# A change to a kernel

A Trainium2 kernel in Tile. Each change is traced through the code before it is run; then its result is given, and at the end why.

## The inputs

From the reference program:

~~~python
D_MODEL = 2048
BATCH = 1
SEQ = 256
DEPTH = 1
POOL_WIDTH = D_MODEL // 2
POOL_WINDOWS = (2, 4, 8, 16)
POOL_GROUPS = len(POOL_WINDOWS)
POOL_GROUP_DIM = POOL_WIDTH // POOL_GROUPS
SB_HEAD_DIM = 128
SB_HEADS = (D_MODEL // 2) // SB_HEAD_DIM
SB_WIDTH = SB_HEADS * SB_HEAD_DIM
N_BRANCHES = 2
IN_WIDTH = POOL_WIDTH + 3 * SB_WIDTH + N_BRANCHES * D_MODEL
D_FF = 4 * D_MODEL
Q_BLOCK = 128
N_MOD = 6
EPS = 1e-6
DEPTH_2 = 2
N_MIXERS = 3
HEAD_DIM = 64
ROPE_DIM = HEAD_DIM // 4
ROPE_THETA = 500000.0
NORM_EPS = 1e-5
A_HEADS = D_MODEL // HEAD_DIM
A_KV_HEADS = A_HEADS // 8
A_GROUP = A_HEADS // A_KV_HEADS
A_WIDTH = A_HEADS * HEAD_DIM
A_KV_WIDTH = A_KV_HEADS * HEAD_DIM
A_IN = 2 * A_WIDTH + 2 * A_KV_WIDTH
A_WINDOW = 128
A_QBLOCK = 128
B_HEADS = D_MODEL // HEAD_DIM
B_KV_GROUPS = 4
B_GROUP = B_HEADS // B_KV_GROUPS
B_WIDTH = B_HEADS * HEAD_DIM
B_KV_WIDTH = B_KV_GROUPS * HEAD_DIM
B_N_BRANCH = 3
B_IN = 2 * B_WIDTH + 6 * B_KV_WIDTH + B_N_BRANCH * B_HEADS
def setup_inputs(seed=0):
    out = dict(first_inputs(seed))
    for name, value in second_inputs(seed + 1).items():
        if name != "x":
            out[name + "_2"] = value
    return out
def setup_inputs(seed=0):
    import zlib
    import numpy as np
    out = dict(_drawn_inputs(seed))
    spreads = {}
    factors = {'norm1_w': 5.214,
     'q_norm_w': 8.0,
     'k_norm_w': 8.0,
     'pool_scale': 3.714,
     'norm_w_2': 8.0,
     'final_norm_w_2': 7.83,
     'a_sinks_2': 4.588,
     'b_cmp_k_pos_2': 8.0,
     'b_cmp_v_pos_2': 16.175}
    for name, (base, spread) in spreads.items():
        noise = np.random.default_rng([zlib.crc32(name.encode()), seed]).standard_normal(out[name].shape)
        drawn = base * np.exp(spread * noise) if base else spread * noise
        out[name] = __import__('jax').numpy.asarray(drawn.astype(out[name].dtype))
    for name, factor in factors.items():
        out[name] = (out[name] * factor).astype(out[name].dtype)
    return out
~~~

## The kernel

This version passes the check below. Parts that the changes do not touch are left out, as marked.

~~~python
import math
from contextlib import ExitStack
import numpy as np
import concourse.bass as bass
import concourse.tile as tile
from concourse import mybir
from concourse._compat import with_exitstack
F32 = mybir.dt.float32
F32R = mybir.dt.float32r
I32 = mybir.dt.int32
AF = mybir.ActivationFunctionType
OP = mybir.AluOpType
AX = mybir.AxisListType
S = 256
D = 2048
KT = 16
BIG = 1.0e30
SET_EXP_TANH = 0
SET_LN_EXP = 6
SET_SIN = 9
class Stream:
    RAW, PARTS, AHEAD = 4, 4, 3
    def __init__(self, nc, pool, items):
        self.nc, self.pool, self.items = nc, pool, items
        self.loaded = self.split = self.used = self.ready = 0
        self.parts = {}
        self.raws = {}
    def _tile(self, tag, dt, bufs):
        return self.pool.tile([128, 1024], dt, tag=tag, name=tag, bufs=bufs)
    def _load(self):
        while self.loaded < len(self.items) and self.loaded - self.split < self.RAW:
            key, ap, (a, b), kind = self.items[self.loaded]
            t = self._tile("raw", F32, self.RAW)
            self.nc.sync.dma_start(t[:, : a * b].rearrange("p (a b) -> p a b", a=a), ap)
            self.raws[self.loaded] = t
            self.loaded += 1
    def fill(self):
        self._load()
        while self.split < self.loaded:
            key, ap, (a, b), kind = self.items[self.split]
            if kind is None and self.ready >= self.AHEAD:
                break
            t = self.raws.pop(self.split)
            n = a * b
            if kind is None:
                h = self._tile("hi", F32R, self.PARTS)
                l = self._tile("lo", F32R, self.PARTS)
                self.nc.scalar.activation(h[:, :n], t[:, :n], AF.Copy)
                self.nc.vector.tensor_sub(l[:, :n], t[:, :n], h[:, :n].bitcast(F32))
                self.parts[self.split] = [v[:, :n].rearrange("p (a b) -> p a b", a=a) for v in (h, l)]
                self.ready += 1
            else:
                kind(key, t[:, :n].rearrange("p (a b) -> p a b", a=a))
            self.split += 1
            self._load()
    def next(self, key):
        self.fill()
        while self.items[self.used][3] is not None:
            self.used += 1
        i = self.used
        assert self.items[i][0] == key, (self.items[i][0], key)
        self.used += 1
        self.ready -= 1
        return self.parts.pop(i)
@with_exitstack
def block_kernel(ctx, tc, x, c, w_ada, b_ada, norm1_w, w_in, q_norm_w, k_norm_w, w_pool, pool_scale, w_a_up,
# ... lines 67 to 69 left out
    con = ctx.enter_context(tc.tile_pool(name="con", bufs=1))
    strm = ctx.enter_context(tc.tile_pool(name="strm", bufs=1))
    bigp = ctx.enter_context(tc.tile_pool(name="bigp", bufs=8))
    wk = ctx.enter_context(tc.tile_pool(name="wk", bufs=1))
    ps = ctx.enter_context(tc.tile_pool(name="ps", bufs=1, space=bass.MemoryType.PSUM))
    dram = ctx.enter_context(tc.tile_pool(name="dram", bufs=1, space=bass.MemoryType.DRAM))
    if MANUAL:
        ctx.enter_context(tc.manual_schedule())
    def b16(name, dt=F32R):
        return bigp.tile([128, 4096], dt, tag="b16", name=name)
    def w2(name, dt=F32, n=512):
        t = wk.tile([128, 512], dt, tag="w2", name=name, bufs=8)
        return t[:, :n]
    def small(name, n, dt=F32):
        t = wk.tile([128, 64], dt, tag="s1", name=name, bufs=8)
        return t[:, :n]
    def const(name, n, dt=F32):
        return con.tile([128, n], dt, name=name)
    def mmb(name="mm"):
        return ps.tile([128, 512], F32, tag="mm", name=name, bufs=2)
    def trb(name="tr"):
        return ps.tile([128, 512], F32, tag="tr", name=name, bufs=2)
    def pvb(name="pv"):
        return ps.tile([128, 512], F32, tag="pv", name=name, bufs=1)
    sc3 = ps.tile([128, 3, 512], F32, tag="sc", name="sc3", bufs=1)
    def act_set(i):
        nc.scalar.add_instruction(mybir.InstLoadActFuncSet(
            name=nc.get_next_instruction_name(), act_func_set_id=i, engine=mybir.EngineType.Activation,
            ins=[], outs=[]))
    act = nc.scalar.activation
    dve = nc.vector
    def mm(o, l, r, start=False, stop=False):
        nc.tensor.matmul(o, l, r, start=start, stop=stop, skip_group_check=True)
    def mm3(o, lh, ll, rh, rl, start=False, stop=False):
        mm(o, lh, rh, start=start)
        mm(o, lh, rl)
        mm(o, ll, rh, stop=stop)
    def f(ap):
        return ap.bitcast(F32)
    def split(h, l, src):
        act(h, src, AF.Copy)
        dve.tensor_sub(l, src, f(h))
    def show(name, ap):
        if dbg is not None:
            dbg(nc, name, ap)
    items = []
    def wblock(key, w, r0, nk, c0, nc_, kind=None):
        items.append((key, w[r0 * 128:(r0 + nk) * 128, c0:c0 + nc_].rearrange("(k p) n -> p k n", p=128),
                      (nk, nc_), kind))
    def wgroup(key, w, c0, width, nk=KT, r0=0):
        kb = 1024 // width
        k = 0
        while k < nk:
            m = min(kb, nk - k)
            wblock(key, w, r0 + k, m, c0, width)
            k += m
    wada, win = w_ada[0], w_in[0]
    acc4 = con.tile([128, 1024], F32, name="acc4")
    cc = {}
    ada_late = []
    def ada0(key, t):
        _, vec, st, q = key
        if q == 0 and vec == 0:
            cc["acc0", st] = acc4[:, (st % 2) * 512:(st % 2 + 1) * 512]
        acc = cc["acc0", st][:, vec * 256:(vec + 1) * 256]
        for i in range(4):
            k = q * 4 + i
            col = cc["c"][:, k:k + 1]
            if k == 0:
                dve.tensor_scalar(acc, t[:, i, :], col, None, op0=OP.mult)
            else:
                dve.scalar_tensor_tensor(acc, t[:, i, :], col, acc, op0=OP.mult, op1=OP.add)
    def ada1(key, t):
        _, vec, grp, q = key
        acc = acc4[:, (grp % 2) * 512:(grp % 2 + 1) * 512]
        for i in range(2):
            k = q * 2 + i
            col = cc["c"][:, k:k + 1]
            if k == 0:
                dve.tensor_scalar(acc, t[:, i, :], col, None, op0=OP.mult)
            else:
                dve.scalar_tensor_tensor(acc, t[:, i, :], col, acc, op0=OP.mult, op1=OP.add)
        if q == 7:
            ada_row(vec, grp, acc)
    for vec in (2, 4, 3, 5):
        for grp in range(4):
            for q in range(8):
                c0 = vec * D + grp * 512
                ada_late.append((("ada", vec, grp, q),
                                 wada[q * 256:(q + 1) * 256, c0:c0 + 512].rearrange("(k p) n -> p k n", p=128),
                                 (2, 512), ada1))
    for st in range(8):
        for vec in (0, 1):
            for q in range(4):
                wblock(("ada0", vec, st, q), wada, q * 4, 4, vec * D + st * 256, 256, ada0)
        for g in range(3):
            wblock(("s0", st, g), win, st * 2, 2, 1024 + 512 * g, 512)
    main = []
    lead = len(items)
    for g in range(2):
        wgroup(("k", g), win, 2560 + 256 * g, 256)
    for g in range(4):
        wgroup(("u", g), win, 256 * g, 256)
    for g in range(4):
        wgroup(("v", g), win, 3072 + 256 * g, 256)
    for g in range(2):
        items.append((("wp", g), w_pool[0, 2 * g:2 * g + 2].rearrange("g (k p) e -> p (g k) e", p=128), (4, 256), None))
    for g in range(8):
        wgroup(("aup", g), w_a_up[0], 256 * g, 256, nk=8)
    for g in range(8):
        wgroup(("ga", g), win, 4096 + 256 * g, 256)
    for g in range(8):
        wgroup(("gb", g), win, 6144 + 256 * g, 256)
        wgroup(("bup", g), w_b_up[0], 256 * g, 256, nk=8)
    for g in range(8):
        wgroup(("wo", g), w_o[0], 256 * g, 256)
    mark = len(items)
    def ff1_items(ch):
        for g in range(8):
            wgroup(("ff1", ch, g), w_ff1[0], ch * 2048 + 256 * g, 256)
    def ff2_items(ch):
        for g in range(8):
            wgroup(("ff2", ch, g), w_ff2[0], 256 * g, 256, r0=ch * 16)
# ... lines 193 to 221 left out
    for g in range(8):
        wgroup(("Bo", g), b_w_out[0], 256 * g, 256)
    def weave(seq, extra, ratio):
        res, owed, e = [], 0.0, 0
        for it in seq:
            res.append(it)
            owed += ratio
            while owed >= 1.0 and e < len(extra):
                res.append(extra[e])
                e += 1
                owed -= 1.0
        return res, extra[e:]
    part1, rest = weave(items[lead:mark - 8], ada_late[:96], 0.62)
    assert not rest, len(rest)
    part2, rest = weave(items[mark:ffend], ada_late[96:], 0.8)
    assert not rest
    items[lead:ffend] = part1 + items[mark - 8:mark] + part2
    st = Stream(nc, strm, items)
    ident = const("ident", 128)
    identr = const("identr", 128, F32R)
    onesf = const("onesf", 128)
    onesr = const("onesr", 32, F32R)
    nonesr = const("nonesr", 128, F32R)
# ... lines 245 to 248 left out
    def rows(ap, n):
        return ap.rearrange("o (k p) -> (o k) p", p=128)
# ... lines 251 to 259 left out
    nc.scalar.dma_start(rows_b[74:90], vc_pos[0].rearrange("(j r) d -> j (r d)", r=2))
    xtok = b16("xtok", F32)
    xt3 = xtok.rearrange("p (t d) -> p t d", t=2)
    for t in range(2):
        nc.sync.dma_start(xt3[:, t, :], x[0, t * 128:(t + 1) * 128, :])
    posi = const("posi", 2, I32)
    nc.scalar.dma_start(posi, positions[0].rearrange("(t p) -> p t", p=128))
    nsink = const("nsink", 32)
    nc.scalar.dma_start(nsink, bass.AP(tensor=a_sinks.tensor, offset=a_sinks.offset, ap=[[0, 128], [1, 32]]))
    gp = nc.gpsimd
    gp.memset(onesf, 1.0)
    gp.memset(ident, 0.0)
    gp.affine_select(out=ident, in_=ident, compare_op=OP.not_equal, fill=1.0, base=0, pattern=[[-1, 128]],
                     channel_multiplier=1)
    for i, v in enumerate((1e-6, 1e-5, 1.0, 0.0)):
        gp.memset(epsc[:, i:i + 1], v)
    dve.tensor_copy(identr, ident)
# ... lines 277 to 289 left out
    sbneg = wk.tile([128, 512], F32R, tag="sqa", name="sbneg", bufs=1)
# ... lines 291 to 309 left out
    half = 8
# ... lines 311 to 327 left out
    for part in (6.0, 0.28125, c3, 2 * math.pi - 6.28125 - c3):
# ... lines 329 to 344 left out
    bada = cola[:, 16:112]
    n1c, n2c = cola[:, 112:128], colb[:, 0:16]
    nac, nbc = colb[:, 16:32], colb[:, 32:48]
    pscol, qnc, knc = colb[:, 48:56], colb[:, 56:57], colb[:, 57:58]
# ... lines 349 to 356 left out
    act_set(SET_LN_EXP)
    def rsqrt(dst, sums, scale, eps_i, tmp, tmp2):
        eps = epsc[:, eps_i:eps_i + 1]
        act(dst, sums, AF.Ln, bias=eps, scale=scale)
        dve.tensor_scalar(tmp, sums, scale, (1e-6, 1e-5)[eps_i], op0=OP.mult, op1=OP.add)
        act(dst, dst, AF.Exp, scale=-0.5)
        dve.tensor_mul(tmp2, dst, dst)
        dve.scalar_tensor_tensor(tmp, tmp2, -0.5, tmp, op0=OP.mult, op1=OP.mult)
        dve.scalar_tensor_tensor(dst, tmp, 1.5, dst, op0=OP.add, op1=OP.mult)
    def to_row_bc(dst, col2):
        p = trb()
        for t in range(2):
            nc.tensor.matmul(p[:, t * 128:(t + 1) * 128], col2[:, t:t + 1].to_broadcast([128, 128]), ident,
                             start=True, stop=True)
        act(dst, p[:, 0:256], AF.Copy)
    ssq = small("ssq", 2)
    junk = b16("junk", F32)
    for t in range(2):
        act(junk[:, t * 2048:(t + 1) * 2048], xt3[:, t, :], AF.Square, accum_out=ssq[:, t:t + 1])
    r1 = small("r1", 2)
    rsqrt(r1, ssq, 1.0 / D, 0, small("ta", 2), small("tb", 2))
    rbc = const("rbc", 256)
    to_row_bc(rbc, r1)
    xT = b16("xT", F32).rearrange("p (k t) -> p k t", k=16)
    for q in range(8):
        p = trb()
        p4 = p.rearrange("p (k t) -> p k t", k=2)
        for i in range(2):
            for t in range(2):
                nc.tensor.transpose(p4[:, i, t * 128:(t + 1) * 128], xt3[:, t, (2 * q + i) * 128:(2 * q + i + 1) * 128],
                                    ident)
        act(xT[:, 2 * q:2 * q + 2, :], p4, AF.Copy)
    xsp = dram.tile([128, 4096], F32, name="xsp")
    gp.dma_start(xsp, xT.rearrange("p k t -> p (k t)"))
    XH = b16("XH").rearrange("p (k t) -> p k t", k=16)
    XL = b16("XL").rearrange("p (k t) -> p k t", k=16)
    modc = const("modc", 96)
    def modulate(kt, src, acol, shcol, H, L):
        t = w2("mt", n=256)
        dve.scalar_tensor_tensor(t, src, acol, rbc, op0=OP.mult, op1=OP.mult)
        act(H[:, kt, :], t, AF.Identity, bias=shcol)
        dve.scalar_tensor_tensor(L[:, kt, :], t, shcol, f(H[:, kt, :]), op0=OP.add, op1=OP.subtract)
    acc6 = [mmb("a0"), mmb("a1"), sc3[:, 0, :], sc3[:, 1, :], sc3[:, 2, :], pvb("a5")]
    acc6 = [a.rearrange("p (j t) -> p j t", j=2) for a in acc6]
    for s in range(8):
        st.fill()
        blocks = [None] * 3
        p = None
        for g in range(3):
            WH, WL = st.next(("s0", s, g))
            if g == 0:
                p = trb("modp")
                a = cc.pop(("acc0", s))
                for i in range(4):
                    nc.tensor.matmul(p[:, i:i + 1], a[:, i * 128:(i + 1) * 128], onesf[:, 0:1], start=True, stop=True)
                k0 = 2 * s
                dve.tensor_add(modc[:, k0:k0 + 2], p[:, 0:2], bada[:, k0:k0 + 2])
                dve.scalar_tensor_tensor(modc[:, 16 + k0:18 + k0], p[:, 2:4], 1.0, bada[:, 16 + k0:18 + k0],
                                         op0=OP.add, op1=OP.add)
                dve.tensor_mul(modc[:, 16 + k0:18 + k0], modc[:, 16 + k0:18 + k0], n1c[:, k0:k0 + 2])
                for i in range(2):
                    kt = k0 + i
                    modulate(kt, xT[:, kt, :], modc[:, 16 + kt:17 + kt], modc[:, kt:kt + 1], XH, XL)
            for i in range(2):
                kt = 2 * s + i
                for j in range(4):
                    o = acc6[2 * g + j // 2][:, j % 2, :]
                    w = slice(j * 128, (j + 1) * 128)
                    mm3(o, WH[:, i, w], WL[:, i, w], XH[:, kt, :], XL[:, kt, :],
                        start=(kt == 0 and j % 2 == 0), stop=(kt == 15))
    show("XH", XH)
    show("XL", XL)
    if stop == "start":
        return
    def gemm_w(key, nk, H, L, evac, width=256, k0=0):
        o = mmb().rearrange("p (j t) -> p j t", j=2)
        kb = 1024 // width
        for b in range(0, nk, kb):
            WH, WL = st.next(key)
            for i in range(kb):
                kt = b + i
                for j in range(2):
                    w = slice(j * 128, (j + 1) * 128)
                    mm3(o[:, j, :], WH[:, i, w], WL[:, i, w], H[:, k0 + kt, :], L[:, k0 + kt, :],
                        start=(kt == 0 and j == 0), stop=(kt == nk - 1))
            if b + kb >= nk:
                evac(o)
            yield
    def gemm_a(key, H, L, evac, width=256, odd=False, ko=0):
# ... lines 446 to 450 left out
        kb = 1024 // width
        b = 0
        while b < KT:
            WH, WL = st.next(key)
# ... lines 455 to 469 left out
        def __init__(self):
            self.q = []
            self.debt = 0.0
        def add(self, g):
            self.q.append(g)
        def step(self, n=1.0):
            self.debt += n
            while self.q and self.debt >= 1.0:
                self.debt -= 1.0
                try:
                    next(self.q[0])
                except StopIteration:
                    self.q.pop(0)
                    self.debt += 1.0
            if not self.q:
                self.debt = 0.0
        def drain(self):
            while self.q:
                self.step(1.0)
    side = Side()
    def run(gen, rate=1.0):
        for _ in gen:
            side.step(rate)
    modrows = dram.tile([64, 128], F32, name="modrows")
    slot = {2: 0, 4: 1, 3: 2, 5: 3}
    def ada_row(vec, grp, acc):
        h = w2("adh", F32R)
        l = w2("adl", F32R)
        split(h, l, acc)
        p = trb("adr")
        mm(p[0:32, :], onesr, h, start=True)
        mm(p[0:32, :], onesr, l, stop=True)
        row = w2("adrow")
        act(row[0:1, :], p[0:1, :], AF.Copy)
        k = slot[vec] * 16 + grp * 4
        gp.dma_start(modrows[k:k + 4, :].rearrange("(o k) p -> o (k p)", o=1), row[0:1, :])
    def ada_cols(vec):
        r = w2("adc", n=128)
        k = slot[vec] * 16
        gp.dma_start(r[0:16], modrows[k:k + 16, :])
        p = trb("adt")
        nc.tensor.transpose(p[:, 0:16], r[0:16], ident[0:16, 0:16])
        dve.tensor_add(modc[:, vec * 16:(vec + 1) * 16], p[:, 0:16], bada[:, vec * 16:(vec + 1) * 16])
        return modc[:, vec * 16:(vec + 1) * 16]
    qT = b16("qT").rearrange("p (h s t) -> p h s t", h=8, s=2)
    kT = b16("kT").rearrange("p (h s t) -> p h s t", h=8, s=2)
    def head_norm(o, dst, h, wcol):
        o = o.rearrange("p j t -> p (j t)")
        raw, sq = w2("hraw"), w2("hsq")
        act(raw, o, AF.Copy)
        act(sq, o, AF.Square)
        p = trb("hn")
        nc.tensor.matmul(p, onesf, sq, start=True, stop=True)
        r = w2("hr")
        rsqrt(r, p, 1.0 / 128, 0, sq, (t2 := w2("ht")))
        dve.scalar_tensor_tensor(raw, raw, wcol, r, op0=OP.mult, op1=OP.mult)
        v = raw.rearrange("p (j t) -> p j t", j=2)
        split(dst[:, h:h + 2, 0, :], dst[:, h:h + 2, 1, :], v)
    for i in range(4):
        head_norm(acc6[i], qT, 2 * i, qnc)
    for i in range(2):
        head_norm(acc6[4 + i], kT, 2 * i, knc)
    for g in range(2):
        run(gemm_w(("k", g), KT, XH, XL, lambda o, g=g: head_norm(o, kT, 4 + 2 * g, knc)))
    show("qT", qT)
    show("kT", kT)
    mixf = b16("mix").rearrange("p (s k t) -> p s k t", s=2, k=8)
    invc = sbk[:, 3072:3136]
    for g, w in enumerate((2, 4, 8, 16)):
        for t in range(w - 1):
            gp.memset(invc[:, g * 16 + t:g * 16 + t + 1], 1.0 / (t + 1))
# ... lines 541 to 545 left out
    def pool_evac(o, g):
        w = (2, 4, 8, 16)[g]
        u = pads[0]
        act(u[:, :, 16:], o, AF.Copy)
        a = u
        for l in range(g + 1):
            b = pads[1 + l % 2]
            dve.tensor_add(b[:, :, 16:], a[:, :, 16:], a[:, :, 16 - 2 ** l:272 - 2 ** l])
            a = b
        p = w2("pooled").rearrange("p (j t) -> p j t", j=2)
        dve.scalar_tensor_tensor(p[:, :, w - 1:], a[:, :, 15 + w:], 1.0 / w, u[:, :, 15 + w:], op0=OP.mult,
                                 op1=OP.subtract)
        for j in range(2):
            dve.tensor_mul(p[:, j, 0:w - 1], a[:, j, 16:15 + w], invc[:, g * 16:g * 16 + w - 1])
        dve.tensor_sub(p[:, :, 0:w - 1], p[:, :, 0:w - 1], u[:, :, 16:15 + w])
        h = mixf[:, 0, 2 * g:2 * g + 2, :]
        l = mixf[:, 1, 2 * g:2 * g + 2, :]
        split(h, l, p)
    for g in range(4):
        run(gemm_w(("u", g), KT, XH, XL, lambda o, g=g: pool_evac(o, g)))
    show("mixf", mixf)
    vt = b16("vt").rearrange("p (s t c) -> p s t c", s=2, t=2)
    def v_evac(o, g):
        for t in range(2):
            c = slice(g * 256, (g + 1) * 256)
            split(vt[:, 0, t, c], vt[:, 1, t, c], o[t])
    for g in range(4):
        run(gemm_a(("v", g), XH, XL, lambda o, g=g: v_evac(o, g)))
    show("vt", vt)
    if stop == "proj":
# ... lines 576 to 592 left out
        for part in spr:
# ... lines 594 to 610 left out
    def mix_evac(o, g):
        for j in range(2):
            kt = 2 * g + j
            col = pscol[:, kt:kt + 1]
            act(mixf[:, 0, kt, :], o[:, j, :], AF.Identity, scale=col)
            dve.scalar_tensor_tensor(mixf[:, 1, kt, :], o[:, j, :], col, f(mixf[:, 0, kt, :]), op0=OP.mult,
                                     op1=OP.subtract)
    for gg in range(2):
        WH, WL = st.next(("wp", gg))
# ... lines 620 to 629 left out
    ya = b16("ya", F32).rearrange("p (k t) -> p k t", k=16)
    def copy_evac(o, dst):
        act(dst, o, AF.Copy)
    for g in range(8):
# ... lines 634 to 641 left out
    def ga_evac(o, g):
        t = w2("ta").rearrange("p (j t) -> p j t", j=2)
        act(t, o, AF.Tanh, scale=0.5)
        y = ya[:, 2 * g:2 * g + 2, :]
        dve.scalar_tensor_tensor(y, t, 1.0, y, op0=OP.add, op1=OP.mult)
    for g in range(8):
        run(gemm_w(("ga", g), KT, XH, XL, lambda o, g=g: ga_evac(o, g)))
    MH = b16("MH").rearrange("p (k t) -> p k t", k=16)
    ML = b16("ML").rearrange("p (k t) -> p k t", k=16)
    def gb_evac(o, g):
        cc["tb"] = w2("tb").rearrange("p (j t) -> p j t", j=2)
        act(cc["tb"], o, AF.Tanh, scale=0.5)
    def yb_evac(o, g):
        t = cc["tb"]
        y = ya[:, 2 * g:2 * g + 2, :]
        dve.scalar_tensor_tensor(t, t, 1.0, o, op0=OP.add, op1=OP.mult)
        dve.tensor_add(y, y, t)
        split(MH[:, 2 * g:2 * g + 2, :], ML[:, 2 * g:2 * g + 2, :], y)
# ... lines 660 to 670 left out
    def sq_add(key, v):
        t = w2("sq").rearrange("p (j t) -> p j t", j=2)
        act(t, v, AF.Square)
        if key not in accs:
            accs[key] = wk.tile([128, 512], F32, tag="sqa", name="sqa", bufs=1).rearrange("p (j t) -> p j t", j=2)
            dve.tensor_copy(accs[key], t)
        else:
            dve.tensor_add(accs[key], accs[key], t)
    def wo_evac(o, g):
        for j in range(2):
            kt = 2 * g + j
            dve.scalar_tensor_tensor(xr[:, kt, :], o[:, j, :], g1[:, kt:kt + 1], xr[:, kt, :], op0=OP.mult, op1=OP.add)
        sq_add("n2", xr[:, 2 * g:2 * g + 2, :])
# ... lines 684 to 688 left out
    s2 = ada_cols(4)
    sh2 = ada_cols(3)
    dve.scalar_tensor_tensor(s2, s2, 1.0, n2c, op0=OP.add, op1=OP.mult)
    def feature_sums(key):
        a = accs.pop(key)
        t = w2("sqs", n=256)
        dve.tensor_add(t, a[:, 0, :], a[:, 1, :])
        return t
    act_set(SET_LN_EXP)
    def row_rsqrt(t, eps_i):
        p = trb("rs")
        nc.tensor.matmul(p[:, 0:256], onesf, t, start=True, stop=True)
        rsqrt(rbc, p[:, 0:256], 1.0 / D, eps_i, w2("ra", n=256), w2("rb", n=256))
# ... lines 702 to 704 left out
    for kt in range(16):
# ... lines 706 to 708 left out
    def ff1_evac(o, ch, g):
        if g == 0:
            fs[ch] = (b16("fH").rearrange("p (k t) -> p k t", k=16), b16("fL").rearrange("p (k t) -> p k t", k=16))
        t = w2("ft").rearrange("p (j t) -> p j t", j=2)
        act(t, o, AF.Relu)
        dve.tensor_mul(t, t, t)
        split(fs[ch][0][:, 2 * g:2 * g + 2, :], fs[ch][1][:, 2 * g:2 * g + 2, :], t)
    def run_ff1(ch):
        for g in range(8):
            run(gemm_w(("ff1", ch, g), KT, H2, L2, lambda o, g=g: ff1_evac(o, ch, g)))
    def norm_operand(g, src, col, H, L):
        for j in range(2):
            kt = 2 * g + j
            act(H[:, kt, :], src[:, j, :], AF.Identity, scale=col[:, kt:kt + 1])
            dve.scalar_tensor_tensor(L[:, kt, :], src[:, j, :], col[:, kt:kt + 1], f(H[:, kt, :]), op0=OP.mult,
                                     op1=OP.subtract)
    HA = {}
    x2sp = dram.tile([8, 128, 512], F32, name="x2sp")
    def ff2_evac(o, ch, g, g2):
        for j in range(2):
            kt = 2 * g + j
            dve.scalar_tensor_tensor(xr[:, kt, :], o[:, j, :], g2[:, kt:kt + 1], xr[:, kt, :], op0=OP.mult, op1=OP.add)
        if ch == 3:
            if g == 0:
                HA["H"] = b16("HA").rearrange("p (k t) -> p k t", k=16)
                HA["L"] = b16("LA").rearrange("p (k t) -> p k t", k=16)
            v = xr[:, 2 * g:2 * g + 2, :]
            sq_add("na", v)
            norm_operand(g, v, nac, HA["H"], HA["L"])
            gp.dma_start(x2sp[g], v.rearrange("p j t -> p (j t)"))
# ... lines 739 to 768 left out
    def rope(v):
# ... lines 770 to 781 left out
        dve.tensor_add(x2, x2, c2)
    def roped_twice(o, col):
        t = acc4.rearrange("p (t h r d) -> p t h r d", t=2, h=4, r=2)
        for i in range(2):
            src = o[i].rearrange("p (h d) -> p h d", h=4)[:, :, None, :].to_broadcast([128, 4, 2, 64])
            act(t[:, i], src, AF.Identity, scale=col[:, i:i + 1])
        rope(t[:, :, :, 0, :])
        dve.tensor_copy(t[:, :, :, 1, 0:16], t[:, :, :, 0, 0:16])
        return t
    def twice_transposed(t, hp):
        p = trb("dup").rearrange("p (h t) -> p h t", h=2)
        for n in range(2):
            for i in range(2):
                nc.tensor.transpose(p[:, n, i * 128:(i + 1) * 128],
                                    t[:, i, 2 * hp + n].rearrange("p r d -> p (r d)"), ident)
        return p
    def v_split(o, H, L, col):
        for i in range(2):
            act(H[:, i, :], o[i], AF.Identity, scale=col[:, i:i + 1])
            dve.scalar_tensor_tensor(L[:, i, :], o[i], col[:, i:i + 1], f(H[:, i, :]), op0=OP.mult, op1=OP.subtract)
    def q_evac(o, dst, ncol):
        t = roped_twice(o, ncol)
        for hp in range(2):
            p = twice_transposed(t, hp)
            d = dst[:, 2 * hp:2 * hp + 2, :]
            act(d, p, AF.Copy)
            dve.tensor_sub(d[64:128], p[64:128], f(d[64:128]))
    def z_evac(o, u):
        zr = w2("zr").rearrange("p (j t) -> p j t", j=2)
        s_ = fslot("s", u, 3).rearrange("p (j t) -> p j t", j=2)
        dve.tensor_mul(zr, o, rbc[:, None, :].to_broadcast([128, 2, 256]))
        act(s_, zr, AF.Tanh, scale=0.5)
        dve.scalar_tensor_tensor(s_, s_, 1.0, zr, op0=OP.add, op1=OP.mult)
    def o_evac(o, t, u):
        o = o.rearrange("p (h t) -> p h t", h=4)
        d = fslot("o", u, 2).rearrange("p (j t) -> p j t", j=2)[:, :, t * 128:(t + 1) * 128]
        act(d[0:64], o[0:64, 0:4:2, :], AF.Copy)
        dve.tensor_copy(d[64:128], o[0:64, 1:4:2, :])
    def combine(u, OH, OL):
        t = w2("og")
        dve.scalar_tensor_tensor(t, fslot("o", u, 2), 0.5, fslot("s", u, 3), op0=OP.mult, op1=OP.mult)
        k = slice(2 * u, 2 * u + 2)
        split(OH[:, k, :], OL[:, k, :], t.rearrange("p (j t) -> p j t", j=2))
    def fslot(kind, u, n):
        i = {"s": 0, "o": 3}[kind] + u % n
        return fx["t"][:, i * 512:(i + 1) * 512]
    fx = {}
    def mixer_groups(which, HX, LX, q_slots, ncol, unit, rate):
        done, gated, joined = set(), set(), set()
        def join():
            for u in sorted(done & gated - joined):
                combine(u, *outs(which))
                joined.add(u)
        def task(u):
            yield from unit(u)
            done.add(u)
            join()
        def q_end(o, g):
            while g >= len(q_slots) and g - len(q_slots) not in done:
                side.step(1.0)
            q_evac(o, q_slots[g % len(q_slots)], ncol)
        def z_end(o, g):
            while g >= 3 and g - 3 not in joined:
                side.step(1.0)
            z_evac(o, g)
            gated.add(g)
            join()
# ... lines 849 to 855 left out
        return outs(which)
    def ttr(dst, src, mask, init, acc):
        dve.tensor_tensor_reduce(out=dst, in0=src, in1=mask, scale=1.0, scalar=init, op0=OP.add, op1=OP.min,
                                 accum_out=acc)
    HA_, LA_ = HA["H"], HA["L"]
# ... lines 861 to 871 left out
    def pt():
        i = ring["i"]
        ring["i"] = (i + 1) % len(ring["t"])
        return ring["t"][i]
    def ak_evac(o):
        t = roped_twice(o, rcol)
        for hp in range(2):
            p = twice_transposed(t, hp)
            split(aK[:, 0, 2 * hp:2 * hp + 2, :], aK[:, 1, 2 * hp:2 * hp + 2, :], p)
    run(gemm_a(("Ak",), HA_, LA_, ak_evac))
    run(gemm_a(("Av",), HA_, LA_, lambda o: v_split(o, aV[:, 0], aV[:, 1], rcol)))
    OG = {}
    bank = {"i": 0}
    def outs(key):
        if key not in OG:
            OG[key] = (b16("OH").rearrange("p (k t) -> p k t", k=16), b16("OL").rearrange("p (k t) -> p k t", k=16))
        return OG[key]
# ... lines 889 to 920 left out
        blocks = [(0, 0), (1, 0), (1, 1)]
# ... lines 922 to 942 left out
    OH, OL = mixer_groups("A", HA_, LA_, qst, nq, a_unit, RATE_A)
    show("AOH", OH)
    show("AOL", OL)
    HB = {}
    x3sp = dram.tile([8, 128, 512], F32, name="x3sp")
# ... lines 948 to 963 left out
    held = {}
    def fetch(src, g):
        if g < 8:
            held[g] = w2("held")
            gp.dma_start(held[g], src[g])
# ... lines 969 to 974 left out
    HB_, LB_ = HB["H"], HB["L"]
# ... lines 976 to 990 left out
    ring.update(i=0, t=[vb[:, 3104:3616], kcb[:, 3168:3680],
                        wk.tile([128, 512], F32R, tag="sqa", name="pts", bufs=1), w2("ptw", F32R)])
# ... lines 993 to 1017 left out
        for kt in range(16):
# ... lines 1019 to 1022 left out
    def bk_evac(o, br):
        t = roped_twice(o, rcol)
        for hp in range(2):
            p = twice_transposed(t, hp)
            for n in range(2):
                for i in range(2):
                    c0 = 272 * i + 128 * br
                    k = Kc[2 * hp + n]
                    src = p[:, n, i * 128:(i + 1) * 128]
                    split(k[:, 0, c0:c0 + 128], k[:, 1, c0:c0 + 128], src)
    gates = fx["t"][:, 3584:3776].rearrange("p (t c) -> p t c", t=2)
    def bvw_evac(o):
        v_split([o[0][:, 0:256], o[1][:, 0:256]], bVw[:, 0], bVw[:, 1], rcol)
        hr = small("hr2", 2)
        dve.tensor_scalar(hr, rcol, 0.5, None, op0=OP.mult)
        for i in range(2):
            act(gates[:, i, :], o[i][:, 256:352], AF.Tanh, scale=hr[:, i:i + 1])
        dve.tensor_scalar(gates, gates, 0.5, 0.5, op0=OP.mult, op1=OP.add)
# ... lines 1041 to 1046 left out
    def hidden(which, key):
        oh, ol = opnd[which]
        o = mmb("hid")[0:60, 0:256]
        for b in range(4):
            WH, WL = st.next(key)
# ... lines 1052 to 1101 left out
    def b_unit(u):
        g = u // 2
        q = qst2[u % 2]
        K = Kc[g]
# ... lines 1106 to 1110 left out
        sm = small("sm", 24).rearrange("p (t b h) -> p t b h", t=2, b=3)
        def dst(t, br, i):
            if br == 0:
                return Pc[:, t, i, 0:16]
            return P0[:, i, br - 1, :] if t == 0 else P1[i][:, br - 1, :]
# ... lines 1116 to 1153 left out
        blocks = [(0, 0, 0), (0, 1, 0), (1, 0, 0), (1, 1, 0), (1, 0, 1), (1, 1, 1)]
        last = {0: 1, 1: 5}
        parts = {}
        o = None
        for n in range(7):
# ... lines 1159 to 1166 left out
            if n > 0:
# ... lines 1168 to 1175 left out
                V = (bVs, bVw)[br]
# ... lines 1177 to 1181 left out
    OH, OL = mixer_groups("B", HB_, LB_, qst2, nq, b_unit, RATE_B)
# ... lines 1183 to 1189 left out
    def bo_evac(o, g):
        c_ = slice(g * 256, (g + 1) * 256)
        xv = held.pop(g).rearrange("p (t c) -> p t c", t=2)
        for t in range(2):
            dve.tensor_add(xv[:, t, :], o[t], xv[:, t, :])
            act(x4[:, t, c_], xv[:, t, :], AF.Square, accum_out=fsq[:, t, g:g + 1])
        dve.tensor_mul(x4[:, :, c_], xv, fnb[:, None, c_].to_broadcast([128, 2, 256]))
        fetch(x3sp, g + 2)
# ... lines 1198 to 1202 left out
    dve.tensor_reduce(ssf, fsq, axis=AX.X, op=OP.add)
    rf = small("rf", 2)
    rsqrt(rf, ssf, 1.0 / D, 1, small("ta", 2), small("tb", 2))
    ov = out[0].rearrange("(t p) d -> t p d", p=128)
    for q in range(2):
        c_ = slice(q * 1024, (q + 1) * 1024)
        act(x4[:, 0, c_], x4[:, 0, c_], AF.Identity, scale=rf[:, 0:1])
        dve.tensor_scalar(x4[:, 1, c_], x4[:, 1, c_], rf[:, 1:2], None, op0=OP.mult)
        nc.sync.dma_start(ov[0, :, c_], x4[:, 0, c_])
        nc.sync.dma_start(ov[1, :, c_], x4[:, 1, c_])
RATE_A = 1.2
RATE_B = 1.9
MANUAL = True
_INS = ['x', 'c', 'w_ada', 'b_ada', 'norm1_w', 'w_in', 'q_norm_w', 'k_norm_w', 'w_pool', 'pool_scale', 'w_a_up',
        'w_b_up', 'w_o', 'norm2_w', 'w_ff1', 'w_ff2', 'positions_2', 'norm_w_2', 'final_norm_w_2', 'a_w_in_2',
        'a_sinks_2', 'a_w_out_2', 'b_w_in_2', 'b_cmp_k_pos_2', 'b_cmp_k_w1_2', 'b_cmp_k_w2_2', 'b_cmp_v_pos_2',
        'b_cmp_v_w1_2', 'b_cmp_v_w2_2', 'b_w_out_2']
_OUTS = [((1, 256, 2048), 'float32')]
def kernel(**inputs):
    import concourse.bacc as _bacc
    from concourse.bass_utils import run_bass_kernel_spmd as _run
    nc = _bacc.Bacc("TRN2", target_bir_lowering=False, num_devices=1)
    arrays, args = {}, []
    for name in _INS:
        a = np.ascontiguousarray(inputs[name])
        arrays[f"in_{name}_dram"] = a
        args.append(nc.dram_tensor(f"in_{name}_dram", a.shape, mybir.dt.from_np(a.dtype), kind="ExternalInput").ap())
    for i, (shape, dtype) in enumerate(_OUTS):
        dt = mybir.dt.from_np(np.dtype(dtype))
        args.append(nc.dram_tensor(f"out_{i}_dram", shape, dt, kind="ExternalOutput").ap())
# ... lines 1233 to 1237 left out
~~~

## The check

Each version is built for the chip and then run in the instruction-level simulator with its race detector on. The run must end, and the outputs must be finite and agree with the reference within bounds. A version can fail by a data race, a semaphore race, a deadlock, NaN or inf, wrong values, a read of memory that it has not written, or a refusal by the build. The simulator fills memory that was never written with NaN and refuses most reads of bytes that still belong to an earlier tile. Tile gives a tile its slot at its first write; tiles of one tag take their slots in the order in which the code first writes them, while other ready work may be reordered; a deadlock over slots is found when the kernel is built.

## Change 1, to the kernel above

~~~diff
--- before.py
+++ after.py
@@ -18,6 +18,7 @@
 SET_EXP_TANH = 0
 SET_LN_EXP = 6
 SET_SIN = 9
+STEPS = ((0, 2), (2, 2), (4, 4), (8, 4), (12, 4))
 class Stream:
     RAW, PARTS, AHEAD = 4, 4, 3
     def __init__(self, nc, pool, items):
@@ -25,6 +26,14 @@
         self.loaded = self.split = self.used = self.ready = 0
         self.parts = {}
         self.raws = {}
+        self.extra = None
+        self.pairs = 0
+    def _pair(self):
+        self.pairs += 1
+        if self.extra and self.pairs % 2:
+            i = (self.pairs // 2) % (len(self.extra) // 2)
+            return self.extra[2 * i:2 * i + 2]
+        return self._tile("hi", F32R, self.PARTS), self._tile("lo", F32R, self.PARTS)
     def _tile(self, tag, dt, bufs):
         return self.pool.tile([128, 1024], dt, tag=tag, name=tag, bufs=bufs)
     def _load(self):
@@ -38,13 +47,12 @@
         self._load()
         while self.split < self.loaded:
             key, ap, (a, b), kind = self.items[self.split]
-            if kind is None and self.ready >= self.AHEAD:
+            if kind is None and self.ready >= (self.AHEAD + (len(self.extra) // 2 if self.extra else 0)):
                 break
             t = self.raws.pop(self.split)
             n = a * b
             if kind is None:
-                h = self._tile("hi", F32R, self.PARTS)
-                l = self._tile("lo", F32R, self.PARTS)
+                h, l = self._pair()
                 self.nc.scalar.activation(h[:, :n], t[:, :n], AF.Copy)
                 self.nc.vector.tensor_sub(l[:, :n], t[:, :n], h[:, :n].bitcast(F32))
                 self.parts[self.split] = [v[:, :n].rearrange("p (a b) -> p a b", a=a) for v in (h, l)]
@@ -73,8 +81,6 @@
     wk = ctx.enter_context(tc.tile_pool(name="wk", bufs=1))
     ps = ctx.enter_context(tc.tile_pool(name="ps", bufs=1, space=bass.MemoryType.PSUM))
     dram = ctx.enter_context(tc.tile_pool(name="dram", bufs=1, space=bass.MemoryType.DRAM))
-    if MANUAL:
-        ctx.enter_context(tc.manual_schedule())
     def b16(name, dt=F32R):
         return bigp.tile([128, 4096], dt, tag="b16", name=name)
     def w2(name, dt=F32, n=512):
@@ -128,17 +134,27 @@
     cc = {}
     ada_late = []
     def ada0(key, t):
-        _, vec, st, q = key
-        if q == 0 and vec == 0:
-            cc["acc0", st] = acc4[:, (st % 2) * 512:(st % 2 + 1) * 512]
-        acc = cc["acc0", st][:, vec * 256:(vec + 1) * 256]
-        for i in range(4):
-            k = q * 4 + i
+        _, vec, stp, q, last = key
+        k0, nk = STEPS[stp]
+        w = nk * 128
+        if q == 0:
+            cc["acc0", stp, vec] = w2("acc0", n=w)
+        if last:
+            row = trb("arow")
+        for i in range(1024 // w):
+            k = q * (1024 // w) + i
             col = cc["c"][:, k:k + 1]
+            if last:
+                nc.tensor.matmul(row[0:1, :w], col, t[:, i, :], start=(i == 0), stop=(k == 15))
+                continue
+            acc = cc["acc0", stp, vec]
             if k == 0:
                 dve.tensor_scalar(acc, t[:, i, :], col, None, op0=OP.mult)
             else:
                 dve.scalar_tensor_tensor(acc, t[:, i, :], col, acc, op0=OP.mult, op1=OP.add)
+        if last:
+            r = cc["row0", stp, vec] = w2("arow_s", n=w)
+            act(r[0:1], row[0:1, :w], AF.Copy)
     def ada1(key, t):
         _, vec, grp, q = key
         acc = acc4[:, (grp % 2) * 512:(grp % 2 + 1) * 512]
@@ -158,18 +174,25 @@
                 ada_late.append((("ada", vec, grp, q),
                                  wada[q * 256:(q + 1) * 256, c0:c0 + 512].rearrange("(k p) n -> p k n", p=128),
                                  (2, 512), ada1))
-    for st in range(8):
-        for vec in (0, 1):
-            for q in range(4):
-                wblock(("ada0", vec, st, q), wada, q * 4, 4, vec * D + st * 256, 256, ada0)
+    def set_blocks(name, cols, pair):
         for g in range(3):
-            wblock(("s0", st, g), win, st * 2, 2, 1024 + 512 * g, 512)
+            wblock((name, pair, g), win, pair * 2, 2, cols[g], 512)
+    SET1, SET2 = (1024, 1536, 2048), (2560, 0, 512)
+    for stp, (k0, nk) in enumerate(STEPS):
+        kb = 1024 // (nk * 128)
+        for q in range(16 // kb):
+            for vec in (0, 1):
+                last = q >= 16 // kb - 1
+                wblock(("ada0", vec, stp, q, last), wada, q * kb, kb, vec * D + k0 * 128, nk * 128, ada0)
+        for pair in range(k0 // 2, (k0 + nk) // 2):
+            set_blocks("s1", SET1, pair)
+        if k0 + nk == 8:
+            for pair in range(4):
+                set_blocks("s2", SET2, pair)
+    for pair in range(4, 8):
+        set_blocks("s2", SET2, pair)
     main = []
     lead = len(items)
-    for g in range(2):
-        wgroup(("k", g), win, 2560 + 256 * g, 256)
-    for g in range(4):
-        wgroup(("u", g), win, 256 * g, 256)
     for g in range(4):
         wgroup(("v", g), win, 3072 + 256 * g, 256)
     for g in range(2):
@@ -231,7 +254,7 @@
                 e += 1
                 owed -= 1.0
         return res, extra[e:]
-    part1, rest = weave(items[lead:mark - 8], ada_late[:96], 0.62)
+    part1, rest = weave(items[lead:mark - 8], ada_late[:96], 0.73)
     assert not rest, len(rest)
     part2, rest = weave(items[mark:ffend], ada_late[96:], 0.8)
     assert not rest
@@ -260,8 +283,6 @@
     nc.scalar.dma_start(rows_b[74:90], vc_pos[0].rearrange("(j r) d -> j (r d)", r=2))
     xtok = b16("xtok", F32)
     xt3 = xtok.rearrange("p (t d) -> p t d", t=2)
-    for t in range(2):
-        nc.sync.dma_start(xt3[:, t, :], x[0, t * 128:(t + 1) * 128, :])
     posi = const("posi", 2, I32)
     nc.scalar.dma_start(posi, positions[0].rearrange("(t p) -> p t", p=128))
     nsink = const("nsink", 32)
@@ -369,10 +390,15 @@
             nc.tensor.matmul(p[:, t * 128:(t + 1) * 128], col2[:, t:t + 1].to_broadcast([128, 128]), ident,
                              start=True, stop=True)
         act(dst, p[:, 0:256], AF.Copy)
+    st.fill()
+    for t in range(2):
+        nc.sync.dma_start(xt3[:, t, :], x[0, t * 128:(t + 1) * 128, :])
+    ssp = small("ssp", 8).rearrange("p (t q) -> p t q", t=2)
+    for t in range(2):
+        for q in range(4):
+            act(w2("junk"), xt3[:, t, q * 512:(q + 1) * 512], AF.Square, accum_out=ssp[:, t, q:q + 1])
     ssq = small("ssq", 2)
-    junk = b16("junk", F32)
-    for t in range(2):
-        act(junk[:, t * 2048:(t + 1) * 2048], xt3[:, t, :], AF.Square, accum_out=ssq[:, t:t + 1])
+    dve.tensor_reduce(ssq, ssp, axis=AX.X, op=OP.add)
     r1 = small("r1", 2)
     rsqrt(r1, ssq, 1.0 / D, 0, small("ta", 2), small("tb", 2))
     rbc = const("rbc", 256)
@@ -396,34 +422,65 @@
         dve.scalar_tensor_tensor(t, src, acol, rbc, op0=OP.mult, op1=OP.mult)
         act(H[:, kt, :], t, AF.Identity, bias=shcol)
         dve.scalar_tensor_tensor(L[:, kt, :], t, shcol, f(H[:, kt, :]), op0=OP.add, op1=OP.subtract)
-    acc6 = [mmb("a0"), mmb("a1"), sc3[:, 0, :], sc3[:, 1, :], sc3[:, 2, :], pvb("a5")]
-    acc6 = [a.rearrange("p (j t) -> p j t", j=2) for a in acc6]
-    for s in range(8):
-        st.fill()
-        blocks = [None] * 3
-        p = None
+    ex = [b16("ex0"), b16("ex1")]
+    st.extra = [t[:, i * 1024:(i + 1) * 1024] for t in ex for i in range(4)]
+    banks6 = [None]
+    def open_banks():
+        b = [mmb("a0"), mmb("a1"), sc3[:, 0, :], sc3[:, 1, :], sc3[:, 2, :], pvb("a5")]
+        banks6[0] = [a.rearrange("p (j t) -> p j t", j=2) for a in b]
+    def set_pair(name, pair, first, last):
         for g in range(3):
-            WH, WL = st.next(("s0", s, g))
-            if g == 0:
-                p = trb("modp")
-                a = cc.pop(("acc0", s))
-                for i in range(4):
-                    nc.tensor.matmul(p[:, i:i + 1], a[:, i * 128:(i + 1) * 128], onesf[:, 0:1], start=True, stop=True)
-                k0 = 2 * s
-                dve.tensor_add(modc[:, k0:k0 + 2], p[:, 0:2], bada[:, k0:k0 + 2])
-                dve.scalar_tensor_tensor(modc[:, 16 + k0:18 + k0], p[:, 2:4], 1.0, bada[:, 16 + k0:18 + k0],
-                                         op0=OP.add, op1=OP.add)
-                dve.tensor_mul(modc[:, 16 + k0:18 + k0], modc[:, 16 + k0:18 + k0], n1c[:, k0:k0 + 2])
-                for i in range(2):
-                    kt = k0 + i
-                    modulate(kt, xT[:, kt, :], modc[:, 16 + kt:17 + kt], modc[:, kt:kt + 1], XH, XL)
+            WH, WL = st.next((name, pair, g))
             for i in range(2):
-                kt = 2 * s + i
+                kt = 2 * pair + i
                 for j in range(4):
-                    o = acc6[2 * g + j // 2][:, j % 2, :]
+                    o = banks6[0][2 * g + j // 2][:, j % 2, :]
                     w = slice(j * 128, (j + 1) * 128)
                     mm3(o, WH[:, i, w], WL[:, i, w], XH[:, kt, :], XL[:, kt, :],
-                        start=(kt == 0 and j % 2 == 0), stop=(kt == 15))
+                        start=(kt == first and j % 2 == 0), stop=(kt == last))
+    def step_mod(stp):
+        k0, nk = STEPS[stp]
+        p = trb("modp")
+        for vec in range(2):
+            a = cc.pop(("acc0", stp, vec))
+            r = cc.pop(("row0", stp, vec))
+            for i in range(nk):
+                o = p[:, vec * nk + i:vec * nk + i + 1]
+                sl = slice(i * 128, (i + 1) * 128)
+                nc.tensor.matmul(o, a[:, sl], onesf[:, 0:1], start=True, stop=False, skip_group_check=True)
+                nc.tensor.matmul(o, r[0:1, sl], onesf[0:1, 0:1], start=False, stop=True, skip_group_check=True)
+        sh, sc_ = modc[:, k0:k0 + nk], modc[:, 16 + k0:16 + k0 + nk]
+        dve.tensor_add(sh, p[:, 0:nk], bada[:, k0:k0 + nk])
+        dve.scalar_tensor_tensor(sc_, p[:, nk:2 * nk], 1.0, bada[:, 16 + k0:16 + k0 + nk], op0=OP.add, op1=OP.add)
+        dve.tensor_mul(sc_, sc_, n1c[:, k0:k0 + nk])
+        for kt in range(k0, k0 + nk):
+            modulate(kt, xT[:, kt, :], modc[:, 16 + kt:17 + kt], modc[:, kt:kt + 1], XH, XL)
+    part = [b16("part0", F32), b16("part1", F32)]
+    part = [[t[:, i * 512:(i + 1) * 512] for i in range(6)] for t in part]
+    open_banks()
+    for stp, (k0, nk) in enumerate(STEPS):
+        st.fill()
+        step_mod(stp)
+        half = 0 if k0 < 8 else 8
+        for pair in range(k0 // 2, (k0 + nk) // 2):
+            set_pair("s1", pair, half, half + 7)
+        if k0 + nk == 8:
+            for i in range(6):
+                act(part[0][i], banks6[0][i].rearrange("p j t -> p (j t)"), AF.Copy)
+            open_banks()
+            for pair in range(4):
+                set_pair("s2", pair, 0, 7)
+            for i in range(6):
+                act(part[1][i], banks6[0][i].rearrange("p j t -> p (j t)"), AF.Copy)
+            open_banks()
+    for i in range(6):
+        dve.tensor_add(part[0][i], part[0][i], banks6[0][i].rearrange("p j t -> p (j t)"))
+    open_banks()
+    for pair in range(4, 8):
+        set_pair("s2", pair, 8, 15)
+    for i in range(6):
+        dve.tensor_add(part[1][i], part[1][i], banks6[0][i].rearrange("p j t -> p (j t)"))
+    st.extra = None
     show("XH", XH)
     show("XL", XL)
     if stop == "start":
@@ -513,24 +570,21 @@
         return modc[:, vec * 16:(vec + 1) * 16]
     qT = b16("qT").rearrange("p (h s t) -> p h s t", h=8, s=2)
     kT = b16("kT").rearrange("p (h s t) -> p h s t", h=8, s=2)
-    def head_norm(o, dst, h, wcol):
-        o = o.rearrange("p j t -> p (j t)")
-        raw, sq = w2("hraw"), w2("hsq")
-        act(raw, o, AF.Copy)
-        act(sq, o, AF.Square)
+    def head_norm(raw, dst, h, wcol):
+        sq = w2("hsq")
+        act(sq, raw, AF.Square)
         p = trb("hn")
         nc.tensor.matmul(p, onesf, sq, start=True, stop=True)
         r = w2("hr")
-        rsqrt(r, p, 1.0 / 128, 0, sq, (t2 := w2("ht")))
+        rsqrt(r, p, 1.0 / 128, 0, sq, w2("ht"))
         dve.scalar_tensor_tensor(raw, raw, wcol, r, op0=OP.mult, op1=OP.mult)
-        v = raw.rearrange("p (j t) -> p j t", j=2)
-        split(dst[:, h:h + 2, 0, :], dst[:, h:h + 2, 1, :], v)
+        split(dst[:, h:h + 2, 0, :], dst[:, h:h + 2, 1, :], raw.rearrange("p (j t) -> p j t", j=2))
     for i in range(4):
-        head_norm(acc6[i], qT, 2 * i, qnc)
+        head_norm(part[0][i], qT, 2 * i, qnc)
     for i in range(2):
-        head_norm(acc6[4 + i], kT, 2 * i, knc)
-    for g in range(2):
-        run(gemm_w(("k", g), KT, XH, XL, lambda o, g=g: head_norm(o, kT, 4 + 2 * g, knc)))
+        head_norm(part[0][4 + i], kT, 2 * i, knc)
+    for i in range(2):
+        head_norm(part[1][i], kT, 4 + 2 * i, knc)
     show("qT", qT)
     show("kT", kT)
     mixf = b16("mix").rearrange("p (s k t) -> p s k t", s=2, k=8)
@@ -546,7 +600,7 @@
     def pool_evac(o, g):
         w = (2, 4, 8, 16)[g]
         u = pads[0]
-        act(u[:, :, 16:], o, AF.Copy)
+        act(u[:, :, 16:], o.rearrange("p (j t) -> p j t", j=2), AF.Copy)
         a = u
         for l in range(g + 1):
             b = pads[1 + l % 2]
@@ -562,7 +616,7 @@
         l = mixf[:, 1, 2 * g:2 * g + 2, :]
         split(h, l, p)
     for g in range(4):
-        run(gemm_w(("u", g), KT, XH, XL, lambda o, g=g: pool_evac(o, g)))
+        pool_evac(part[1][2 + g], g)
     show("mixf", mixf)
     vt = b16("vt").rearrange("p (s t c) -> p s t c", s=2, t=2)
     def v_evac(o, g):
@@ -1212,7 +1266,6 @@
         nc.sync.dma_start(ov[1, :, c_], x4[:, 1, c_])
 RATE_A = 1.2
 RATE_B = 1.9
-MANUAL = True
 _INS = ['x', 'c', 'w_ada', 'b_ada', 'norm1_w', 'w_in', 'q_norm_w', 'k_norm_w', 'w_pool', 'pool_scale', 'w_a_up',
         'w_b_up', 'w_o', 'norm2_w', 'w_ff1', 'w_ff2', 'positions_2', 'norm_w_2', 'final_norm_w_2', 'a_w_in_2',
         'a_sinks_2', 'a_w_out_2', 'b_w_in_2', 'b_cmp_k_pos_2', 'b_cmp_k_w1_2', 'b_cmp_k_w2_2', 'b_cmp_v_pos_2',
~~~

### Trace

1. The hunks, in order.
- `STEPS`: five k-ranges, (0,2), (2,2), (4,4), (8,4), (12,4).
- `_pair`: odd pairs come from `extra`, even ones from tags `hi`/`lo` (4 slots). The lookahead is 3, or 7 with `extra`.
- `manual_schedule` and `MANUAL` are removed.
- `ada0`: accumulators become `w2("acc0")`; the last block goes by matmul into `trb("arow")` and is copied to `w2("arow_s")`. Tags `w2` (8 slots) and `tr` (2 slots).
- Item list: `s1`/`s2` blocks replace `s0`, `k`, `u`. The weave ratio becomes 0.73.
- The `x` load moves behind a new `st.fill()`. Squares go to eight `w2("junk")` tiles and `ssp`, then a `tensor_reduce`.
- Main loop: `ex0`, `ex1`, `part0`, `part1` (tag `b16`), `open_banks`, `set_pair`, `step_mod` with `trb("modp")`.
- `head_norm` and `pool_evac` read `part` in SBUF.

2. Does the weave assert hold? After `lead`: v 16, wp 2, aup 16, ga 32, gb 32, bup 16, wo 32, total 146. Minus 8 is 138, and 138 × 0.73 = 100.7 ≥ 96. The old count was 162 × 0.62 = 100.4, which agrees. `assert not rest` holds.

3. Do the keys and columns match? Items run s1 pairs 0 to 3, s2 pairs 0 to 3 (at `k0 + nk == 8`), s1 pairs 4 to 7, s2 pairs 4 to 7. The `set_pair` calls follow the same order. `SET1` covers columns 1024 to 2559: q in banks 0 to 3, k heads 0 to 3 in banks 4 and 5. `SET2` covers 2560 to 3071 (k heads 4 to 7, `part[1][0:2]`) and 0 to 1023 (u, `part[1][2 + g]`). The readers use exactly these indices.

4. How far does the first `st.fill()` run? `extra` is None, so the break is `kind is None and self.ready >= 3`.
- Step 0 has kb = 1024 // 256 = 4, so q = 0..3 times two vecs gives 8 `ada0` items. Their kind is set, so none breaks.
- s1 pair 0, g = 0..2, follows: ready goes 1, 2, 3.
- Step 1's 8 `ada0` items come next. Their kind is not None, so they are all processed too.
- s1 pair 1, g = 0 breaks the loop.
Both steps 0 and 1 are therefore traced before the squares.

5. How many `w2` slots does that take? Per step, `if q == 0: cc["acc0", stp, vec] = w2("acc0", n=w)` gives two tiles, first written by the `k == 0` `tensor_scalar`. `if last:` gives two `w2("arow_s")`, written by `act(r[0:1], ...)`. That is four per step and eight for two steps, against `tag="w2", ... bufs=8`. The first-write order is acc(0,0), acc(0,1), row(0,0), row(0,1), then the same four for step 1. Setup lines that are left out may hold `w2` tiles; that could only raise the count.

6. What frees those eight? `acc0` is last read by `nc.tensor.matmul(o, a[:, sl], onesf[:, 0:1], ...)` and `row0` only by `nc.tensor.matmul(o, r[0:1, sl], ...)`, both in `step_mod`. Both write `o`, a column of `p = trb("modp")`. No slot returns before `modp` of step 0 has been written.

7. What needs a ninth? `act(w2("junk"), xt3[...], AF.Square, accum_out=ssp[:, t, q:q + 1])` is the next first write of tag `w2`. The old `junk` was a `b16` tile, so this demand is new. The instruction waits for a release from step 6.

8. Can `modp` be written first, now that the scheduler is free? From the first `st.fill()` on, the order of first writes in tag `tr` is: four `arow`, then `p = trb()` in `to_row_bc`, eight transpose tiles, more `arow` from the next fill, then `modp`. Tiles of one tag are first written in code order, so reordering cannot move `modp` ahead of the `to_row_bc` tile. That tile's first write is the matmul on `col2[:, t:t + 1]`, which is `r1`. The chain is:
- `r1` comes from `rsqrt(r1, ssq, ...)`;
- `ssq` comes from `dve.tensor_reduce(ssq, ssp, ...)`;
- `ssp` comes from the `junk` activations;
- `junk` waits for a `w2` slot;
- the slot waits for the `modp` matmuls;
- `modp` waits for the `to_row_bc` tile.
The chain closes on itself on every schedule.

9. Does the second fill have the same problem? At stp = 0, `extra` is set and the limit is 7. s1 pair 1 takes ready to 6, then step 2's 16 `ada0` items (kb = 2, q = 0..7) are traced before `step_mod(0)`. Its `acc0` tiles again need slots held by steps 0 and 1. Its raw blocks cycle through 4 `raw` slots, so the q = 7 blocks cannot load until the q = 0 blocks are consumed into `acc0`. Step 2's `arow` tiles need the q = 7 blocks and precede `modp` in tag `tr`. This is a second cycle, independent of `junk`.

10. Is the `extra` ring overwritten early? `i = (pairs // 2) % 4` gives pairs 5, 7, 9, 11 the indices 2, 3, 0, 1, and pair 13 returns to 2. The reuse distance is 8 pairs with at most 7 ready, and the previous pair's matmuls are traced before the next `st.next`. No live pair is hit. At the start, pairs 1, 2, 3, 4, 6 want five `hi` slots of four, so pair 6 waits for pair 1's matmuls, which sit behind `modulate` and so behind the cycles above.

11. PSUM groups. The Trainium skill's page "PSUM — Partial Sum Buffer" states that a start clears the written-bits of the whole bank on the quadrants written, leaving the data. In `step_mod` each column's start and accumulate are adjacent, so earlier columns are complete when their bits are cleared, and their values remain. The second matmul has K = 1 and M = 128 and adds the row part, k = 12..15 in step 0, to the k = 0..11 sum. In `set_pair`, `start=(kt == first and j % 2 == 0)` fires once per bank, and the j-odd half overwrites on clear bits. Each half-sum is copied or added into `part` before the banks restart.

12. Operands and names. `col` is an fp32 [128,1] stationary operand with an fp32 moving block of at most 512 columns. `dve.tensor_add(part, part, bank)` has one PSUM input. `ssp` has all 8 columns written before the reduce. `half` ends at 8, its earlier value. Printed `b16` tiles at this stage are `xtok`, `xT`, `XH`, `XL`, `ex0`, `ex1`, `part0`, `part1`, eight of eight; the allocation of `sbk` is left out, and any excess would again be a slot wait. Whether the left-out part of `kernel` names `MANUAL` is not visible.

13. Weighing. The arithmetic, keys and PSUM flags check out. The `w2`/`tr` cycle of steps 5 to 8 is certain and is met first, at the first `junk` write; the cycle of step 9 stands behind it. Both are slot deadlocks, so the forecast is that the build reports a deadlock before anything is simulated.

Verdict before the run: it deadlocks (chance of passing: 3 in 100).

### Result

The version deadlocked.

~~~text
DeadlockException: Deadlock detected!
Tile junk_329 (needed by I-330, InstActivation from kernel.py::399) is waiting for a slot of tag 'w2' of pool 'wk' (bufs=8); all of that tag's slots are held by acc0_196, acc0_203, acc0_270, acc0_277, arow_s_239, arow_s_248, arow_s_313, arow_s_322.
Tile hi_432 (needed by I-434, InstActivation from kernel.py::56) is waiting for a slot of tag 'hi' (without tag= or offset=, a tile's tag is its name) of pool 'strm' (bufs=4); all of that tag's slots are held by hi_252, hi_258, hi_264, hi_422.
Tile raw_430 (needed by I-431, InstDMACopy from kernel.py::43) is waiting for a slot of tag 'raw' (without tag= or offset=, a tile's tag is its name) of pool 'strm' (bufs=4); all of that tag's slots are held by raw_306, raw_315, raw_324, raw_426.
If the tiles on a line above must be live at the same time, raise bufs= for their tag or give some of them another tag.
  line 1286, in kernel: with tile.TileContext(nc) as tc:
~~~

## Trying a fix

Steps 5 to 8 found it: junk_329 needs a ninth w2 slot while the four acc0 and four arow_s tiles wait for modp, queued in tr behind to_row_bc. Forming modc inside ada0 frees them and also removes the second cycle, step 9.

~~~diff
--- before.py
+++ after.py
@@ -134,4 +134,23 @@
     cc = {}
     ada_late = []
+    modc = const("modc", 96)
+    def mod_cols(stp):
+        k0, nk = STEPS[stp]
+        p = trb("modp")
+        for vec in range(2):
+            a = cc.pop(("acc0", stp, vec))
+            r = cc.pop(("row0", stp, vec))
+            for i in range(nk):
+                ca = vec * nk + i
+                cr = 2 * nk + ca
+                sl = slice(i * 128, (i + 1) * 128)
+                nc.tensor.matmul(p[:, ca:ca + 1], a[:, sl], onesf[:, 0:1], start=True, stop=True)
+                nc.tensor.matmul(p[:, cr:cr + 1], r[0:1, sl], onesf[0:1, 0:1], start=True, stop=True)
+        sh, sc_ = modc[:, k0:k0 + nk], modc[:, 16 + k0:16 + k0 + nk]
+        dve.tensor_add(sh, p[:, 0:nk], bada[:, k0:k0 + nk])
+        dve.tensor_add(sh, sh, p[:, 2 * nk:3 * nk])
+        dve.scalar_tensor_tensor(sc_, p[:, nk:2 * nk], 1.0, bada[:, 16 + k0:16 + k0 + nk], op0=OP.add, op1=OP.add)
+        dve.tensor_add(sc_, sc_, p[:, 3 * nk:4 * nk])
+        dve.tensor_mul(sc_, sc_, n1c[:, k0:k0 + nk])
     def ada0(key, t):
         _, vec, stp, q, last = key
@@ -156,4 +175,6 @@
             r = cc["row0", stp, vec] = w2("arow_s", n=w)
             act(r[0:1], row[0:1, :w], AF.Copy)
+            if vec == 1:
+                mod_cols(stp)
     def ada1(key, t):
         _, vec, grp, q = key
@@ -417,5 +438,4 @@
     XH = b16("XH").rearrange("p (k t) -> p k t", k=16)
     XL = b16("XL").rearrange("p (k t) -> p k t", k=16)
-    modc = const("modc", 96)
     def modulate(kt, src, acol, shcol, H, L):
         t = w2("mt", n=256)
@@ -441,17 +461,4 @@
     def step_mod(stp):
         k0, nk = STEPS[stp]
-        p = trb("modp")
-        for vec in range(2):
-            a = cc.pop(("acc0", stp, vec))
-            r = cc.pop(("row0", stp, vec))
-            for i in range(nk):
-                o = p[:, vec * nk + i:vec * nk + i + 1]
-                sl = slice(i * 128, (i + 1) * 128)
-                nc.tensor.matmul(o, a[:, sl], onesf[:, 0:1], start=True, stop=False, skip_group_check=True)
-                nc.tensor.matmul(o, r[0:1, sl], onesf[0:1, 0:1], start=False, stop=True, skip_group_check=True)
-        sh, sc_ = modc[:, k0:k0 + nk], modc[:, 16 + k0:16 + k0 + nk]
-        dve.tensor_add(sh, p[:, 0:nk], bada[:, k0:k0 + nk])
-        dve.scalar_tensor_tensor(sc_, p[:, nk:2 * nk], 1.0, bada[:, 16 + k0:16 + k0 + nk], op0=OP.add, op1=OP.add)
-        dve.tensor_mul(sc_, sc_, n1c[:, k0:k0 + nk])
         for kt in range(k0, k0 + nk):
             modulate(kt, xT[:, kt, :], modc[:, 16 + kt:17 + kt], modc[:, kt:kt + 1], XH, XL)
@@ -477,9 +484,9 @@
         dve.tensor_add(part[0][i], part[0][i], banks6[0][i].rearrange("p j t -> p (j t)"))
     open_banks()
+    st.extra = None
     for pair in range(4, 8):
         set_pair("s2", pair, 8, 15)
     for i in range(6):
         dve.tensor_add(part[1][i], part[1][i], banks6[0][i].rearrange("p j t -> p (j t)"))
-    st.extra = None
     show("XH", XH)
     show("XL", XL)
~~~

Each step now releases its four w2 tiles from its own blocks. Pair 6 still waits for pair 1, but leaves three raw slots for step 2. Separate modp columns need no matmul order between sum and row. Clearing extra before the last twelve pairs frees ex0 and ex1 before kT. SBUF is unchanged. Unprinted b16 tiles, a fill before bada, or a later fault exposed by free scheduling remain the risks. Chance of passing: 66 in 100.

The patched version passed the check.

The pass shows that the patched version builds and computes right values in the simulator; it was not run on a chip. It cures the cycle: each step's sums are folded as its last block is traced. It stops filling the `extra` tiles before the last twelve `s2` blocks are taken; those already split by then stay where they are. That move of `st.extra = None`, and the separate `modp` columns, were not run alone, so neither is proven necessary. Giving `acc0` a home outside `w2`, with room for the six tiles live by step 2, is another place to mend; it was not run. Two of the forecast's risks, the unprinted `b16` tiles and a fill before `bada`, rested on left-out lines.

## Why change 1 failed

The rule that decides the case is the check's, not a skill page's: tiles of one tag are first written in code order, so free scheduling cannot move `modp` ahead of the `to_row_bc` tile. The message names the wait for a `w2` slot but not this link, which the code supplies.

Before the change, `junk` was a `b16` tile and the accumulators lay in `acc4`, so neither took a `w2` slot.

On a chip. The build stops while the instructions are being ordered, so no program exists and nothing reaches a chip.

The trace in hindsight. Steps 5 to 8 decided it, and they hold. The message's eight holders settle step 5's doubt: no left-out setup tile holds a `w2` slot when the build stops. It also bears out step 10's fifth `hi` tile. Step 9's second cycle follows from the code, but the message does not name it and it was not run alone; the patched version lacks it, since `modp` of step 0 is now written before step 2's `arow` tiles in code order. The fifth `hi` tile remains in the patched version and is only a wait. Step 12 rested on left-out lines for the dtype of `col`, for `sbk` and for `MANUAL`.

To carry over. When a change moves tiles into a shared tag or moves a prefetching call earlier, run the prefetch by hand to its break, count the tiles of that tag still live, and check whether the instruction that frees them waits, through data or through first-write order in another tag, on the next tile of the full tag.
